# A change to a kernel

A Trainium2 kernel in Tile. Each change is traced through the code before it is run; then its result is given, and at the end why.

## The inputs

From the reference program:

~~~python
D_MODEL = 1024
BATCH = 1
SEQ = 512
DEPTH = 1
DEC_BATCH = 8
DEC_SEQ = 8
PAST_LEN = 4096
PAGE_SIZE = 128
N_MEM = 256
CONV_WIDTH = 3
D_CONV = D_MODEL
RWKV_HEAD = 64
RWKV_HEADS = D_MODEL // RWKV_HEAD
D_RWKV = RWKV_HEADS * RWKV_HEAD
DECAY_LORA = 64
ICL_LORA = 64
MEM_HEADS = 4
MEM_HEAD_DIM = D_MODEL // MEM_HEADS
D_MEM = MEM_HEADS * MEM_HEAD_DIM
N_BRANCH = 3
D_SHIFT = 3 * D_RWKV + DECAY_LORA + ICL_LORA
D_IN = 4 * D_CONV + D_SHIFT + D_RWKV + 2 * D_MEM + N_BRANCH * D_MODEL
NORM_EPS = 1e-6
GN_EPS = RWKV_HEAD * 1e-5
kernel_name = 'hybrid_shortconv_rwkv7_memxattn_step'
_first_inputs = setup_inputs
_narrow_inputs = setup_inputs
~~~

The reference program's inputs, by name, type and shape:

~~~text
x_prompt: float32 [1, 512, 1024]
x_sample: float32 [8, 8, 1024]
mem_prompt: float32 [1, 256, 1024]
cache_mem_k: float32 [1, 8, 256, 4, 256]
cache_mem_v: float32 [1, 8, 256, 4, 256]
state_conv: float32 [1, 8, 2, 1024]
state_shift: float32 [1, 8, 3200]
state_wkv: float32 [1, 8, 16, 64, 64]
norm_in: float32 [1, 1024]
w_in: float32 [1, 1024, 13440]
conv_w: float32 [1, 3, 1024]
conv_b: float32 [1, 1024]
shift_mu: float32 [1, 3200]
decay_w0: float32 [1, 1024]
decay_up: float32 [1, 64, 1024]
icl_a0: float32 [1, 1024]
icl_up: float32 [1, 64, 1024]
k_k: float32 [1, 1024]
k_a: float32 [1, 1024]
r_k: float32 [1, 16, 64]
ln_x_g: float32 [1, 1024]
ln_x_b: float32 [1, 1024]
norm_mem: float32 [1, 1024]
w_mem_kv: float32 [1, 1024, 2048]
w_branch: float32 [1, 3, 1024, 1024]
w_out: float32 [1, 1024, 1024]
norm_final: float32 [1024]
~~~

## The kernel

This version passes the check below. Parts that the changes do not touch are left out, as marked.

~~~python
from contextlib import ExitStack
import numpy as np
import concourse.bass as bass
import concourse.tile as tile
from concourse import mybir
from concourse._compat import with_exitstack
F32 = mybir.dt.float32
F32R = mybir.dt.float32r
AF = mybir.ActivationFunctionType
ALU = mybir.AluOpType
AX = mybir.AxisListType
PSUM = bass.MemoryType.PSUM
DRAM = bass.MemoryType.DRAM
TICK = [0]
KBUF = (7, 9)
KB = 2
WARM = 12
XS = (2, 3, 5, 6)
AH = 3
LK = 1
XL2 = 4
MLAG = 51
XLAG = 19
CB = 2
MANUAL = {mybir.EngineType.PE}
T = 576
HT = 288
CD = float(np.exp(-0.5))
PCOL = {}
# ... lines 30 to 35 left out
NPAR = _n
CCOL = {}
# ... lines 38 to 41 left out
NCONST = _n
WH, WB, WC, WG, WP, WGR, WQ, WGM, WM = 0, 8, 16, 24, 32, 57, 65, 73, (81, 89, 97)
def v3(t):
    return t.rearrange("p (h t) -> p h t", h=2)
def pr(t):
    return v3(t)[:, :, 0:256]
def sm(t):
    return v3(t)[:, :, 256:288]
def cs(c):
    return slice(c * 64, c * 64 + 64)
def c9(t):
    return t.rearrange("p (c t) -> p c t", t=64)
def f2(t, c):
    return t[:, c].rearrange("p n t -> p (n t)")
PARTS = ((slice(0, 256), 256), (slice(256, 576), 320))
@with_exitstack
def hybrid_step(ctx, tc, x_nat, x_t, mem_t, w_in, w_br, w_mk, w_mv, w_o, kc, vc, swkv,
# ... lines 59 to 61 left out
    V, S, G, TE, DMA = (nc.vector, nc.scalar, nc.gpsimd, nc.tensor, nc.sync)
    def tt(e, out, a, b, op):
        e.tensor_tensor(out=out, in0=a, in1=b, op=op)
    def stt(out, a, s, b, op0, op1):
        V.scalar_tensor_tensor(out=out, in0=a, scalar=s, in1=b, op0=op0, op1=op1)
    def act(out, in_, f=AF.Copy, **k):
        S.activation(out, in_, f, **k)
    ctx.enter_context(tc.manual_schedule(engines=MANUAL))
    cst = ctx.enter_context(tc.tile_pool(name="cst", bufs=1))
    wp = ctx.enter_context(tc.tile_pool(name="wp", bufs=2))
    keep = ctx.enter_context(tc.tile_pool(name="keep", bufs=1))
    drp = ctx.enter_context(tc.tile_pool(name="drp", bufs=2, space=DRAM))
    pm = ctx.enter_context(tc.tile_pool(name="pm", bufs=2, space=PSUM))
    psd = ctx.enter_context(tc.tile_pool(name="psd", bufs=2, space=PSUM))
    pch = ctx.enter_context(tc.tile_pool(name="pch", bufs=1, space=PSUM))
    NC1 = CCOL["init"][0]
    idt = cst.tile([128, 128], F32, name="idt")
    NX = NC1 - 128
    con = cst.tile([128, NX + 200 + 128 + T // 2], F32, name="con", tag="cx")
    par = cst.tile([128, NPAR], F32, name="par")
    DMA.dma_start(out=par, in_=par_d)
    def cc(n):
        a, b = CCOL[n]
        return con[:, a - 128:b - 128]
    def pc(n, j):
        a = PCOL[n][0] + j
        return par[:, a:a + 1]
    def pcs(n):
        a, b = PCOL[n]
        return par[:, a:b]
# ... lines 92 to 94 left out
    nhalf = cst.tile([128, 16], F32, name="nhalf")
# ... lines 96 to 100 left out
    omm = cst.tile([128, 25], F32, name="omm")
    V.tensor_scalar(omm, pcs("mu"), -1.0, 1.0, op0=ALU.mult, op1=ALU.add)
    w0h = cst.tile([128, 16], F32, name="w0h")
    a, b = PCOL["w0"][0], PCOL["a0"][1]
    V.tensor_scalar(w0h, par[:, a:b], 0.5, None, op0=ALU.mult)
    kah = cst.tile([128, 16], F32, name="kah")
    V.tensor_scalar(kah[:, 0:8], pcs("k_a"), 0.5, None, op0=ALU.mult)
    V.tensor_scalar(kah[:, 8:16], pcs("k_a"), -0.5, 1.0, op0=ALU.mult, op1=ALU.add)
    cvo = cst.tile([128, 8, 18], F32, name="cvo")
    sho = cst.tile([128, 25, 9], F32, name="sho")
    xh = keep.tile([128, 8, T], F32R, name="xh", tag="s1")
    xl = keep.tile([128, 8, T], F32R, name="xl", tag="s2")
    def inv_rms(tr, ntok, half, pool, ones, lags, out):
        nt = (ntok + 127) // 128
        sq = pool.tile([128, ntok], F32, name="sq")
        for k in range(8):
            t = pool.tile([128, ntok], F32, name="xn", bufs=2)
            act(sq if k == 0 else t, tr[k], AF.Square)
            if k:
                tt(V, sq, sq, t, ALU.add)
        yield lags[0]
        z = psd.tile([128, 512], F32, name="s")
        ss = pool.tile([128, nt], F32, name="ss")
        rs = pool.tile([128, nt], F32, name="rs%d" % nt)
        for i in range(nt):
            n = min(128, ntok - i * 128)
            TE.matmul(z[0:n, i:i + 1], sq[:, i * 128:i * 128 + n], ones[:, 0:1], start=True, stop=True)
        nf = ntok // 128
        for q in (slice(0, nf), slice(nf, nt))[:1 + (nt > nf)]:
            n = 128 if q.start == 0 else ntok - nf * 128
            V.tensor_scalar(ss[0:n, q], z[0:n, q], 1.0 / 1024, 1e-6, op0=ALU.mult, op1=ALU.add)
            tt(G, rs[0:n, q], ss[0:n, q], nhalf[0:n, q], ALU.pow)
        dgs = []
        for i in range(nt):
            n = min(128, ntok - i * 128)
            dg = pool.tile([128, 128], F32, name="dg%d" % i)
# ... lines 137 to 139 left out
        bc = [pch.tile([128, 512], F32, name=n) for n in "co"[:ntok // half]]
        for i in range(nt):
            n = min(128, ntok - i * 128)
            t0 = i * 128
            while t0 < i * 128 + n:
                h = t0 // half
                t1 = min(i * 128 + n, (h + 1) * half)
                TE.matmul(bc[h][:, t0 - h * half:t1 - h * half], ones[0:n],
                          dgs[i][0:n, t0 - i * 128:t1 - i * 128], start=True, stop=True)
                t0 = t1
        out += [rs, bc]
    lw = [cst.tile([128, 1024], F32R, name="lw%d" % i) for i in range(2)]
    up, dn = slice(0, 64), slice(64, 128)
    def stacks(out, a, b):
        act(out[0][up], a[up])
        act(out[1][dn], a[dn])
        act(out[0][dn], b[dn])
        act(out[1][up], b[up])
    def lora_weights(pool):
        for i in range(2):
            cols = slice(512 * i, 512 * i + 512)
            a, b = (pool.tile([128, 512], F32, name="lt", bufs=4) for _ in range(2))
            DMA.dma_start(out=a, in_=lora_d[:, cols])
            DMA.dma_start(out=b[up], in_=lora_d[dn, cols])
            DMA.dma_start(out=b[dn], in_=lora_d[up, cols])
            stacks([w[:, cols] for w in lw], a, b)
            for o, q in ((0, dn), (1, up)):
                tt(V, lw[o][q, cols], b[q], lw[o][q, cols].bitcast(F32), ALU.subtract)
    lo_eng = [G]
    nload = [0]
    def wload(src, pool=wp, bufs=(3, 3)):
        out = []
        for i in range(2):
            w = pool.tile([128, 512], F32, name="w", bufs=bufs[0])
            DMA.dma_start(out=w, in_=src[:, i * 512:i * 512 + 512])
            h = pool.tile([128, 512], F32R, name="wh", bufs=bufs[1])
            l = pool.tile([128, 512], F32R, name="wl", bufs=bufs[1])
            act(h, w)
            tt(lo_eng[nload[0] % len(lo_eng)], l, w, h.bitcast(F32), ALU.subtract)
            nload[0] += 1
            out.append((h, l))
        return out
    def mm(src, rh=None, rl=None, n=HT, ps=None, parts=None):
# ... lines 183 to 186 left out
        if ps is None:
            ps = pm.tile([128, 2, 512], F32, name="m")
        for k in range(8):
            h, l = parts[k // 4]
            f = slice(k % 4 * 128, k % 4 * 128 + 128)
            for i, (a, b) in enumerate(((h, rh), (h, rl), (l, rh))):
                for hf in range(nh):
# ... lines 194 to 198 left out
    def m3(ps):
        return ps[:, :, 0:HT]
    class Lane:
        def __init__(self):
            self.q, self.cur, self.wait = [], None, 0
        def busy(self):
            return self.cur is not None or bool(self.q)
        def step(self):
            if self.wait > 0:
                self.wait -= 1
                return
            if self.cur is None:
                if not self.q:
                    return
                self.cur = self.q.pop(0)
            try:
                self.wait = next(self.cur) or 0
            except StopIteration:
                self.cur, self.wait = None, 0
    chain_lane, post_lane, prep_lane, inv_lane, mrg_lane = (Lane() for _ in range(5))
    lanes = [chain_lane, post_lane, mrg_lane, inv_lane, prep_lane]
    def drive(main):
        for _ in main:
            TICK[0] += 1
            for ln in lanes:
                ln.step()
    SLOTS = ("s3", "s3c", "s3d", "s3b")
    with tc.tile_pool(name="xi", bufs=1) as xi:
        mtr = xi.tile([128, 8, 256], F32, name="mtr")
        trs = [keep.tile([128, 2, T], F32, name="tr", tag=t) for t in SLOTS]
        tr = [trs[k // 2][:, k % 2, :] for k in range(8)]
        ones = xi.tile([128, 128], F32, name="ones")
        V.memset(ones, 1.0)
        mh = xi.tile([128, 8, 256], F32R, name="mh")
        ml = xi.tile([128, 8, 256], F32R, name="ml")
        def mem():
            for k in range(8):
                g = pc("norm_mem", k)
                act(mh[:, k, :], mtr[:, k, :], scale=g)
                stt(ml[:, k, :], mtr[:, k, :], g, mh[:, k, :].bitcast(F32), ALU.mult, ALU.subtract)
        mrs, xrs = [], []
        kst = keep.tile([128, 8, 256], F32, name="kst", tag="s4")
        bcs = xi.tile([128, 256], F32, name="bcs")
        def mem_rms():
            yield from inv_rms([mtr[:, k, :] for k in range(8)], 256, 256, xi, ones, (MLAG, 8), mrs)
            act(bcs, mrs[1][0][:, 0:256])
        def norm_x():
            yield from inv_rms(tr, T, HT, xi, ones, (XLAG, XL2), xrs)
            for k in range(8):
                xn = xi.tile([128, T], F32, name="xn", bufs=2)
                for h in range(2):
                    stt(v3(xn)[:, h], v3(tr[k])[:, h], pc("norm_in", k), xrs[1][h][:, 0:HT], ALU.mult, ALU.mult)
                act(xh[:, k, :], xn)
                tt(V, xl[:, k, :], xn, xh[:, k, :].bitcast(F32), ALU.subtract)
        def kout(j, ps):
            while not mrs:
                yield 0
            tt(V, kst[:, j, :], ps[:, j % 2, 0:256], bcs, ALU.mult)
            if j % 4 == 3:
                S.dma_start(out=o_mk[j - 3:j + 1].rearrange("j p m -> p j m"), in_=kst[:, j - 3:j + 1, :])
        def ahead(n):
            if n < 8:
                nxt.append(wload(w_mk[n].rearrange("p k f -> p (k f)"), xi, KBUF))
            elif n < 16:
                nxt.append(wload(w_mv[n - 8], xi, KBUF))
        nxt = []
        def load_x(j):
            for i in range(4):
                if XS[i] == j:
                    DMA.dma_start(out=trs[i], in_=x_t[:, 2 * i:2 * i + 2])
                    if i == 3:
                        prep_lane.q.append(norm_x())
        def kv():
            z = psd.tile([128, 512], F32, name="s")
            for _ in range(WARM):
                TE.matmul(z[:, 0:128], ones, ones, start=True, stop=True)
            DMA.dma_start(out=mtr[:, 0], in_=mem_t[:, 0])
            ahead(0)
# ... lines 277 to 283 left out
            for j in range(8):
                if j % 2 == 0:
                    ps = pm.tile([128, 2, 512], F32, name="m")
# ... lines 287 to 290 left out
            pv = [pm.tile([128, 2, 512], F32, name="m") for _ in range(2)]
            for k in range(8):
# ... lines 293 to 300 left out
                for q in range(4):
                    t, n = (q // 2, q % 2) if k == 7 else (q % 2, q // 2)
                    h, l = parts[n]
                    ts = slice(t * 128, t * 128 + 128)
                    for i, (a, b) in enumerate(((mh, h), (mh, l), (ml, h))):
                        TE.matmul(pv[t][:, n, :], a[:, k, ts], b,
                                  start=(k == 0 and i == 0), stop=(k == 7 and i == 2))
                    yield
            for t in range(2):
                st = xi.tile([128, 1024], F32, name="vst")
# ... lines 311 to 317 left out
    def slots(tag, n):
        t = keep.tile([128, n, T], F32, name="t" + tag, tag=tag)
        return [t[:, j, :] for j in range(n)]
    yc = sum((slots(t, 2) for t in SLOTS[:3]), [])
    orw = slots("s4", 7)
    el = ctx.enter_context(tc.tile_pool(name="el", bufs=1, reuse_waits="tile"))
    def etile(tag, dt=F32, **k):
        return el.tile([128, T], dt, name="e" + tag, tag=tag, **k)
    QT = ("r", "k", "A", "B", "C", "D", "E1", "F")
    qt = []
    def queries():
        for j in range(8):
            ps = yield from mm(w_in[WQ + j])
            t = etile(QT[j])
            act(v3(t), m3(ps), scale=1.0 / 16)
            qt.append(t)
            yield "tile"
    with ExitStack() as rctx:
        shf = rctx.enter_context(tc.tile_pool(name="shf", bufs=1, reuse_waits="tile"))
        rw = rctx.enter_context(tc.tile_pool(name="rw", bufs=2, reuse_waits="tile"))
        cvp = rctx.enter_context(tc.tile_pool(name="cvp", bufs=1, reuse_waits="tile"))
        def shift(ps, idx, out, flat=True):
            E = shf.tile([128, 513 + 72], F32, name="E", tag="E")
# ... lines 341 to 343 left out
            act(E[:, 1:513].rearrange("p (h t) -> p h t", h=2), ps[:, :, 0:256], scale=mu)
            act(Es[:, :, 0:1], shp[:, idx, :].unsqueeze(2), scale=mu)
            for hf in range(2):
                act(Es[:, 4 * hf:4 * hf + 4, 1:9],
# ... lines 348 to 352 left out
            if flat:
                out = c9(out)
                stt(out[:, 0:8].rearrange("p (h c) t -> p h (c t)", h=2), ps[:, :, 0:256], om,
                    E[:, 0:512].rearrange("p (h t) -> p h t", h=2), ALU.mult, ALU.add)
            for hf in range(2):
                if not flat:
                    stt(out[:, 4 * hf:4 * hf + 4], c9(ps[:, hf, 0:256]), om,
                        c9(E[:, 256 * hf:256 * hf + 256]), ALU.mult, ALU.add)
                stt(out[:, 8, 32 * hf:32 + 32 * hf].rearrange("p (b t) -> p b t", t=8),
                    ps[:, hf, 256:288].rearrange("p (b t) -> p b t", t=8), om,
                    Es[:, 4 * hf:4 * hf + 4, 0:8], ALU.mult, ALU.add)
        def conv(j):
            U = cvp.tile([128, 514 + 80], F32, name="U")
# ... lines 366 to 369 left out
            c = cvp.tile([128, T], F32, name="c")
# ... lines 371 to 384 left out
            def up(i):
                return U[:, i:i + 512].rearrange("p (h t) -> p h t", h=2)
            def us(i, hf):
                return Us[:, 4 * hf:4 * hf + 4, i:i + 8]
            def ys(hf):
                return v3(y)[:, hf, 256:288].rearrange("p (b t) -> p b t", t=8)
# ... lines 391 to 394 left out
            for i in (1, 2):
                stt(pr(y), up(i), w[i], pr(y), ALU.mult, ALU.add)
                for hf in range(2):
                    stt(ys(hf), us(i, hf), w[i], ys(hf), ALU.mult, ALU.add)
            yield "tile"
            ps = yield from mm(w_in[WB + j])
# ... lines 401 to 403 left out
            th = cvp.tile([128, T], F32, name="c")
            act(v3(th), m3(ps), AF.Tanh, scale=0.5)
            stt(v3(th), v3(th), 1.0, m3(ps), ALU.add, ALU.mult)
            tt(G, y, y, th, ALU.mult)
            yield "tile"
        lxt = keep.tile([128, 2, T], F32R, name="lx", tag="s3b")
        lx = [lxt[:, i, :] for i in range(2)]
        xlo = [keep.tile([128, T], F32R, name="xlo", tag="s4b"),
               rw.tile([128, T], F32R, name="xlo1", bufs=1)]
        blkr = rw.tile([128, 128], F32R, name="blkr", bufs=1)
        def lora():
            act(blkr, cc("blk"))
            ps = yield from mm(w_in[WP + 24])
            lor, swp = etile("A"), etile("B")
            shift(ps, 24, lor)
            act(lor[up], lor[up], AF.Tanh)
            S.dma_start(out=swp[dn], in_=lor[up])
            S.dma_start(out=swp[up], in_=lor[dn])
            stacks(lx, lor, swp)
            for o, (a, b) in enumerate(((lor, swp), (swp, lor))):
                tt(V, xlo[o][up], a[up], lx[o][up].bitcast(F32), ALU.subtract)
                tt(V, xlo[o][dn], b[dn], lx[o][dn].bitcast(F32), ALU.subtract)
        sb = rw.tile([128, 2, 128], F32, name="sb", bufs=1)
        G.memset(sb, 0.0)
        zini = rw.tile([108, 352], F32, name="zini", bufs=1)
        S.dma_start(out=zini, in_=const_d[0:108, NC1:NC1 + 352])
        osb = []
        for i in range(2):
            t = rw.tile([128, 5, 2, 64], F32, name="osb%d" % i, bufs=1)
            G.memset(t[64:128, 4], 0.0)
            osb.append(t)
        sel8 = cc("sel").unsqueeze(2).to_broadcast([128, 8, 64])
        def stile():
            return psd.tile([128, 512], F32, name="s")
# ... lines 438 to 442 left out
        HOPU = 6
        HOP = 6
        READY = 56
        INVS = 2
        def proj(p, i):
            ps = yield from mm(w_in[WP + 8 * i + p])
            if i < 2:
                t = etile("rk"[i])
                shift(ps, 8 * i + p, t)
            else:
                t = fvas[p]
                shift(ps, 8 * i + p, t[:, :, 0, :], flat=False)
            got[p, i] = t
        got, fvas = {}, {}
        def prep(p):
            r, k = got[p, 0], got[p, 1]
            fs = slice(p * 128, p * 128 + 128)
            A = etile("A")
            B = etile("B")
            C = etile("C")
            D = etile("D")
            E1 = etile("E1")
            F = etile("F")
            R = etile("R")
            for o, t in ((0, A), (1, B)):
                for hs, n in PARTS:
                    z = stile()
                    TE.matmul(z[:, :n], lw[o][:, fs], lx[o][:, hs], start=True, stop=False)
                    TE.matmul(z[:, :n], lw[o][:, fs], xlo[o][:, hs], start=False, stop=True)
                    act(t[:, hs], z[:, :n], AF.Tanh, scale=0.5, bias=w0h[:, 8 * o + p:8 * o + p + 1])
                yield 5
            act(R, k, AF.Square, scale=pc("k_k", p))
            V.tensor_scalar(A, A, 1.0, None, op0=ALU.add)
            V.tensor_tensor_scan(out=D, data0=rst, data1=A, initial=0.0, op0=ALU.mult, op1=ALU.add)
            yield 5
            tt(V, A, D, A, ALU.subtract)
            act(C, D, AF.Exp, scale=-CD / 2)
            yield 3
            act(D, D, AF.Exp, scale=CD / 2)
            act(F, k, scale=pc("k_k", p))
            act(E1, B, AF.Identity, scale=kah[:, p:p + 1], bias=kah[:, 8 + p:9 + p])
            yield 3
            tt(V, E1, E1, k, ALU.mult)
            act(A, A, AF.Exp, scale=-CD / 2)
            z = stile()
            for c in range(9):
                TE.matmul(z[64:128, 2 * c:2 * c + 2], R[:, cs(c)], cc("blk")[:, 0:128:64], start=True, stop=True)
            rn = rw.tile([128, 9, 2], F32, name="rn", bufs=3)
            rn2 = rn[64:128].rearrange("p c h -> p (c h)")
            V.tensor_scalar(rn2, z[64:128, 0:18], 2.0, 2e-12, op0=ALU.mult, op1=ALU.add)
            V.reciprocal(rn2, rn2)
            yield 5
            while moved[0] < p - 1 or done[0] < p - 1:
                yield 0
            fkb = rw.tile([128, 9, 2, 64], F32, name="fkb", bufs=2)
            fva = fvas[p] = rw.tile([128, 9, 3, 64], F32, name="fva", bufs=2)
            tt(V, fkb[:, :, 0, :], c9(E1), c9(D), ALU.mult)
            tt(G, fva[:, :, 2, :], c9(r), c9(C), ALU.mult)
            tt(V, fva[:, :, 1, :], c9(F), c9(A), ALU.mult)
            tt(V, F, F, D, ALU.mult)
            stt(fkb[:, :, 1, :], c9(B), 1.0, c9(F), ALU.add, ALU.mult)
            pcl = rw.tile([128, 16], F32, name="pcl")
            G.tensor_copy(pcl[:, 0:8], C[:, 0:512].rearrange("p (c t) -> p c t", t=64)[:, :, 63])
            G.tensor_copy(pcl[:, 8:16], C[:, 512:576].rearrange("p (c t) -> p c t", t=8)[:, :, 7])
            yield 8
            def ar(c):
                return fva[:, c, 1:3, :].rearrange("p n t -> p (n t)")
            msk = rw.tile([128, 2, 9, 128], F32, name="msk")
            hr = [slice(64 * h, 64 * h + 64) for h in range(2)]
            for g in range(2):
                zs = [stile(), stile()]
                for i in range(4):
                    c = 4 * g + i
                    for h in range(2):
                        TE.matmul(zs[h][:, i * 128:i * 128 + 128], f2(fkb, c)[hr[h]], ar(c)[hr[h]],
                                  start=True, stop=True)
                for h in range(2):
                    tt(V, msk[:, h, 4 * g:4 * g + 4, :], zs[h].rearrange("p (c t) -> p c t", c=4),
                       cc("mgp").unsqueeze(1).to_broadcast([128, 4, 128]), ALU.mult)
                yield 6
            fks = f2(fkb, 8)
            zs = [stile(), stile()]
            for h in range(2):
                TE.matmul(zs[h][:, 0:128], fks[hr[h]], ar(8)[hr[h]], start=True, stop=True)
            for h in range(2):
                tt(V, msk[:, h, 8, :], zs[h][:, 0:128], cc("mgs"), ALU.mult)
            for h in range(2):
                for e, a in ((V, 0), (G, 64)):
                    mh_ = msk[64:128, h, :, a:a + 64]
                    tt(e, mh_, mh_, rn[64:128, :, h:h + 1].to_broadcast([64, 9, 64]), ALU.mult)
            scr = drp.tile([36, 32, 32], F32, name="scr")
            sco = drp.tile([36, 33, 32], F32, name="sco")
            mu_ = msk.rearrange("p h c t -> p (h c) t")
            for bl in range(2):
                q0 = 64 + 32 * bl
                S.dma_start(out=scr[18 * bl:18 * bl + 18].rearrange("u s t -> s u t"),
                            in_=mu_[q0:q0 + 32, :, 32 * bl:32 * bl + 32])
            while inv_lane.busy():
                yield 0
            nin = rw.tile([108, 32, 32], F32, name="nin", bufs=1)
            for q in range(3):
                S.dma_start(out=nin[36 * q:36 * q + 36], in_=scr)
            want[0] = p + 1
            inv_lane.q.append(invert(p, msk, mu_, nin, sco, fkb, fva, pcl, rn))
            while (p, 2) not in got:
                yield 0
            stt(E1, E1, pc("r_k", p), r, ALU.mult, ALU.mult)
            eh, el_ = etile("R", F32R), etile("A", F32R)
# ... lines 551 to 553 left out
            if p == 7:
                orw.extend(slots("s4b", 1))
            for hs, n in PARTS:
                z = stile()
                TE.matmul(z[:, :n], blkr, eh[:, hs], start=True, stop=False)
                TE.matmul(z[:, :n], blkr, el_[:, hs], start=False, stop=True)
                h = int(n > 256)
                tt(V, pr(orw[p])[:, h].rearrange("p (c t) -> p c t", t=64),
# ... lines 562 to 566 left out
        def invert(p, msk, mu_, nin, sco, fkb, fva, pcl, rn):
            yield 28
            zp = pch.tile([128, 512], F32, name="c")
            Z = zp[0:108, 0:352].rearrange("p (m k) -> p m k", k=32)
            tmp = rw.tile([108, 11 * 32], F32, name="tmp", bufs=1)
            act(zp[0:108, 0:352], zini)
            for j in range(31):
                nm, nk = j // 3 + 1, 31 - j
                tv = tmp[:, 0:nm * nk].rearrange("p (m k) -> p m k", k=nk)
                tt(V, tv, Z[:, 0:nm, j:j + 1].to_broadcast([108, nm, nk]),
                   nin[:, j:j + 1, j + 1:32].to_broadcast([108, nm, nk]), ALU.mult)
                tt(V, Z[:, 0:nm, j + 1:32], Z[:, 0:nm, j + 1:32], tv, ALU.subtract)
                if j % INVS == INVS - 1:
# ... lines 580 to 585 left out
            for bl in range(2):
                q0 = 64 + 32 * bl
                S.dma_start(out=mu_[q0:q0 + 32, :, 32 * bl:32 * bl + 32],
                              in_=sco[18 * bl:18 * bl + 18, 0:32, :].rearrange("u s t -> s u t"))
            mrg_lane.q.append(merge(p, msk, fkb, fva, pcl, rn, TICK[0] + READY))
        def merge(p, msk, fkb, fva, pcl, rn, ready):
            fks = f2(fkb, 8)
            chk = [None] * 9
            vu = [None] * 9
            def move(g):
                z = stile()
                for i in range(4):
                    TE.transpose(z[:, i * 128:i * 128 + 128], f2(fkb, 4 * g + i), ident)
                t = rw.tile([128, 4, 128], F32, name="chk%d" % g, bufs=1)
                chunk_rows(t, z.rearrange("p (c t) -> p c t", c=4), slice(4 * g, 4 * g + 4))
                chk[4 * g:4 * g + 4] = [t[:, i, :] for i in range(4)]
                yield 5
                z = stile()
                for i in range(4):
                    TE.transpose(z[:, i * 128:i * 128 + 128],
                                 fva[:, 4 * g + i, 0:2, :].rearrange("p n t -> p (n t)"), ident)
                t = rw.tile([128, 4, 128], F32, name="vu%d" % g, bufs=1)
                act(t, z.rearrange("p (c t) -> p c t", c=4))
                vut[g] = t
                vu[4 * g:4 * g + 4] = [t[:, i, :] for i in range(4)]
            def chunk_rows(out, z, cl):
                act(out[0:64], z[0:64])
                n = cl.stop - cl.start
                tt(V, out[64:128].rearrange("p c (h t) -> p c h t", h=2),
                   z[64:128].rearrange("p c (h t) -> p c h t", h=2),
                   rn[64:128, cl, :].unsqueeze(3).to_broadcast([64, n, 2, 64]), ALU.mult)
            def wy(cl):
                n = len(cl)
                za, zw = stile(), stile()
                for i, c in enumerate(cl):
                    for h in range(2):
                        hs = slice(h * 64, h * 64 + 64)
                        TE.matmul(za[64:128, i * 128 + h * 64:i * 128 + h * 64 + 64], msk[0:64, h, c, 0:64],
                                  vu[c][0:64, hs], start=True, stop=True)
                        TE.matmul(zw[64 * h:64 * h + 64, i * 64:i * 64 + 64], vu[c][64:128, hs],
                                  msk[64:128, h, c, 0:64], start=True, stop=True)
                yt = el.tile([128, n, 128], F32, name="yt", tag="v", bufs=2)
                act(yt[64:128], za[64:128, 0:128 * n].rearrange("p (c t) -> p c t", c=n))
                if n == 4:
                    V.tensor_copy(fva[:, cl[0]:cl[0] + 4, 1, :], zw[:, 0:256].rearrange("p (c t) -> p c t", t=64))
                else:
                    V.tensor_copy(rws[:, 0, :], zw[:, 0:64])
                yield 5
                z = stile()
                for i, c in enumerate(cl):
                    for h in range(2):
                        hs = slice(h * 64, h * 64 + 64)
                        TE.matmul(z[64:128, i * 128 + h * 64:i * 128 + h * 64 + 64], msk[64:128, h, c, 0:64],
                                  yt[64:128, i, hs], start=True, stop=True)
                act(vut[cl[0] // 4][64:128], z[64:128, 0:128 * n].rearrange("p (c t) -> p c t", c=n))
                for c in cl:
                    ys[c] = True
            ys = [None] * 9
            vut = [None] * 3
            rws = rw.tile([128, 2, 64], F32, name="rws", bufs=1)
            while prog[0] < 9 * (p - 1) + 4 or (p, 2) not in got:
                yield 0
            yield from move(0)
            while TICK[0] < ready:
                yield 0
            t1 = el.tile([128, 16, 32], F32, name="t1", tag="v", bufs=2)
            for h in range(2):
                V.transpose(t1[64:96, 8 * h:8 * h + 8, :], msk[64:96, h, 0:8, 0:32])
            yield 4
            z = stile()
            for u in range(16):
                h, c = u // 8, u % 8
                TE.matmul(z[96:128, u * 32:u * 32 + 32], msk[64:96, h, c, 32:64], t1[64:96, u, :],
                          start=True, stop=True)
            act(t1[96:128], z[96:128].rearrange("p (u t) -> p u t", u=16))
            yield 5
            z = stile()
            for u in range(16):
                h, c = u // 8, u % 8
                TE.matmul(z[64:96, u * 32:u * 32 + 32], t1[96:128, u, :], msk[96:128, h, c, 32:64],
                          start=True, stop=True)
            for h in range(2):
                V.tensor_copy(msk[64:96, h, 0:8, 32:64],
                              z[64:96, h * 256:h * 256 + 256].rearrange("p (u t) -> p u t", u=8))
            yield 7
            yield from wy([0, 1, 2, 3])
            chain_lane.q.append(chain(p, msk, fva, chk, vu, ys, rws, pcl))
            while prog[0] < 9 * (p - 1) + 8:
                yield 0
            yield from move(1)
            yield 5
            yield from wy([4, 5, 6, 7])
            while snew[0] < p:
                yield 0
            z = stile()
            TE.transpose(z[:, 0:128], fks, ident)
            TE.transpose(z[:, 128:256], fva[:, 8, 0:2, :].rearrange("p n t -> p (n t)"), ident)
            t = rw.tile([128, 2, 128], F32, name="chs", bufs=1)
            z = z[:, 0:256].rearrange("p (c t) -> p c t", c=2)
            chunk_rows(t[:, 0:1], z[:, 0:1], slice(8, 9))
            act(t[:, 1], z[:, 1])
            G.tensor_copy(rws[:, 1, :], fva[:, 8, 2, :])
            chk[8] = t[:, 0, :]
            vu[8] = t[:, 1, :]
            vut[2] = t[:, 1:2]
            yield 6
            yield from wy([8])
            moved[0] = p + 1
        def chain(p, msk, fva, chk, vu, ys, rws, pcl):
            zsb = rw.tile([128, 2, 64], F32, name="zsb", bufs=1)
            def sample_s0():
                z = stile()
                z3 = z[:, 0:128].rearrange("p (n t) -> p n t", n=2)
                for b in range(8):
                    for h in range(2):
                        rows = slice(64 * h, 64 * h + 64)
                        TE.matmul(z3[rows, :, 8 * b:8 * b + 8], S0[rows, cs(b)], rws[rows, :, 8 * b:8 * b + 8],
                                  start=True, stop=True)
                act(zsb, z3)
            ob = osb[p % 2]
            for c in range(9):
                while ys[c] is None:
                    yield 0
                if c == 4:
                    while snew[0] < p:
                        yield 0
                    S0 = rw.tile([128, 512], F32, name="S0", bufs=1)
# ... lines 713 to 720 left out
                if c == g0:
                    po = pch.tile([128, 512], F32, name="o")
                cols = slice((c - g0) * 128, (c - g0) * 128 + 128)
                if c:
                    TE.matmul(po[:, cols], wr.rearrange("p n t -> p (n t)"), cur, start=(c == g0),
                              stop=False, skip_group_check=True)
                    tt(V, vu[c][64:128], po[0:64, cols], vu[c][64:128], ALU.add)
                if 0 < c < 8:
                    act(nxt, cur, scale=pcl[:, c:c + 1])
                yield HOPU
                last = c == 8 or c % 2 == 1
                if last:
                    n = c + 1 - g0
                    for i in range(n):
                        for h in range(2):
                            TE.matmul(po[64:128, i * 128 + h * 64:i * 128 + h * 64 + 64], msk[:, h, g0 + i, 64:128],
                                      vu[g0 + i][:, h * 64:h * 64 + 64], start=False,
                                      stop=(c == 8 and h == 1), skip_group_check=True)
                if c < 8:
                    ps = po[:, 256 + (c - g0) * 128:384 + (c - g0) * 128]
                    TE.matmul(ps, chk[c], vu[c], start=(c == 0), stop=(c % 2 == 1), skip_group_check=True)
                    for h in range(2):
                        rows = slice(64 * h, 64 * h + 64)
                        d = nxt[rows, h * 64:h * 64 + 64]
                        b = ps[rows, h * 64:h * 64 + 64]
                        if c:
                            stt(d, b, pcl[rows, c:c + 1], d, ALU.mult, ALU.add)
                        else:
                            V.tensor_scalar(d, b, pcl[rows, c:c + 1], None, op0=ALU.mult)
# ... lines 750 to 754 left out
            for h in range(2):
                rows = slice(64 * h, 64 * h + 64)
                S.dma_start(out=o_wp[p, rows, :], in_=sb[rows, 0, h * 64:h * 64 + 64])
            done[0] = p + 1
            post_lane.q.append(post(p, S0, vu[8], chk[8], pcl))
        def post(p, S0, vu8, chk8, pcl):
            ms = [rw.tile([128, 8, 64], F32, name="mb", tag="mb", bufs=1),
                  el.tile([128, 8, 64], F32, name="mb1", tag="v", bufs=2)]
            for h in range(2):
                tt(G, ms[h], vu8[:, h * 64:h * 64 + 64].unsqueeze(1).to_broadcast([128, 8, 64]), sel8, ALU.mult)
            yield 17
            z = stile()
            for h in range(2):
                TE.matmul(z[64 * h:64 * h + 64], chk8[:, h * 64:h * 64 + 64], ms[h].rearrange("p b v -> p (b v)"),
                          start=True, stop=True)
            tt(V, S0, z, S0, ALU.add)
            snew[0] = p + 1
            tt(G, S0.rearrange("p (b v) -> p b v", b=8), S0.rearrange("p (b v) -> p b v", b=8),
               pcl[:, 8:16].unsqueeze(2).to_broadcast([128, 8, 64]), ALU.mult)
            S.dma_start(out=o_ws[p], in_=S0)
            ob = osb[p % 2]
            of = ob.rearrange("p c h v -> p (c h) v")
            st = rw.tile([128, 3, 10], F32, name="st", bufs=1)
            V.tensor_reduce(st[:, 0, :], of, axis=AX.X, op=ALU.add)
            V.tensor_scalar(st[:, 0, :], st[:, 0, :], 1.0 / 64, None, op0=ALU.mult)
            tt(G, of, of, st[:, 0, :].unsqueeze(2).to_broadcast([128, 10, 64]), ALU.subtract)
            yield 1
            sq = rw.tile([128, 10, 64], F32, name="sq", tag="mb", bufs=1)
            act(sq, of, AF.Square)
            V.tensor_reduce(st[:, 1, :], sq, axis=AX.X, op=ALU.add)
            G.tensor_scalar(st[:, 1, :], st[:, 1, :], 1.0 / 64, 64e-5, op0=ALU.mult, op1=ALU.add)
            tt(G, st[:, 2, :], st[:, 1, :], nhalf[:, 0:10], ALU.pow)
            yield 12
            tt(G, of, of, st[:, 2, :].unsqueeze(2).to_broadcast([128, 10, 64]), ALU.mult)
            yield 15
            sq2 = ob.rearrange("p c h v -> p c (h v)")
            z = stile()
            for i in range(4):
                TE.transpose(z[:, i * 128:i * 128 + 128], sq2[:, i, :], ident)
            gn = shf.tile([128, T], F32, name="gn", tag="E")
            act(pr(gn), z.rearrange("p (h t) -> p h t", h=2), AF.Identity, scale=pc("ln_g", p), bias=pc("ln_b", p))
            z = stile()
            TE.transpose(z[:, 0:128], sq2[:, 4, :], ident)
            act(sm(gn), z[:, 0:64].rearrange("p (h t) -> p h t", h=2), AF.Identity, scale=pc("ln_g", p), bias=pc("ln_b", p))
            tt(G, orw[p], orw[p], gn, ALU.add)
        def rwkv_main():
            yield from lora()
            n = [0, 0]
            def filler():
                for j in range(8):
                    while j >= 6 and want[0] < 8:
                        yield
                        yield "tile"
                    yield from conv(j)
                yield from queries()
            cg = filler()
            more = True
            while True:
                p = n[0] // 2
                if n[1] in fvas:
# ... lines 815 to 821 left out
                elif more:
                    more = False
                    for x in cg:
                        if x == "tile":
                            more = True
                            break
                        yield
# ... lines 829 to 833 left out
    S.dma_start(out=o_conv, in_=cvo)
    S.dma_start(out=o_shift, in_=sho)
    late = ctx.enter_context(tc.tile_pool(name="late", bufs=1, reuse_waits="tile"))
    acc = late.tile([128, 8, T], F32, name="acc")
    def split(ys):
        yh = late.tile([128, 8, T], F32R, name="yh", tag="yh")
        yl = late.tile([128, 8, T], F32R, name="yl", tag="yl")
        for k in range(8):
            act(yh[:, k, :], ys[k])
            tt(V, yl[:, k, :], ys[k], yh[:, k, :].bitcast(F32), ALU.subtract)
        return yh, yl
    def branch(i, yh, yl, first=False, merged=None):
        for j in range(8):
# ... lines 847 to 850 left out
            if first:
                stt(v3(acc[:, j, :]), v3(th), 1.0, m3(ps), ALU.add, ALU.mult)
                continue
            stt(v3(th), v3(th), 1.0, m3(ps), ALU.add, ALU.mult)
            if merged is None:
                tt(G, acc[:, j, :], acc[:, j, :], th, ALU.add)
            else:
                mgh, mgl = merged
                tt(G, th, acc[:, j, :], th, ALU.add)
                act(mgh[j], th, scale=0.5)
                stt(mgl[:, j, :], th, 0.5, mgh[j].bitcast(F32), ALU.mult, ALU.subtract)
    parts = split(yc)
    kvt = []
    def load_kv(h, tag):
        t = keep.tile([128, 2, 2, 256], F32, name="kv", tag=tag)
        DMA.dma_start(out=t[:, 0], in_=o_mk[2 * h:2 * h + 2].rearrange("j p m -> p j m"))
        DMA.dma_start(out=t[:, 1], in_=o_mv[:, h * 256:h * 256 + 256].rearrange("(i p) f -> p i f", p=128))
        kvt.append(t)
    for h in range(3):
        load_kv(h, SLOTS[h])
    kvl = keep.tile([128, 2, 2, 256], F32R, name="kvl", tag=SLOTS[3])
    def stile():
        return psd.tile([128, 512], F32, name="s")
    with ExitStack() as actx:
        wk = actx.enter_context(tc.tile_pool(name="wk", bufs=2, reuse_waits="tile"))
        def softmax(z):
            mx = wk.tile([128, 2, 2], F32, name="mx")
            zz = z.rearrange("p (i m) -> p i m", i=2)
            V.tensor_reduce(mx[:, 0, :], zz, axis=AX.X, op=ALU.max, negate=True)
            pe = el.tile([128, 2, 256], F32, name="pe", tag="R")
            for i in range(2):
                act(pe[:, i, :], zz[:, i, :], AF.Exp, bias=mx[:, 0, i:i + 1], accum_out=mx[:, 1, i:i + 1])
            rc = wk.tile([128, 2], F32, name="rc")
            V.reciprocal(rc, mx[:, 1, :])
            tt(G, pe, pe, rc.unsqueeze(2).to_broadcast([128, 2, 256]), ALU.mult)
            return pe
        turn = [0]
        def halves(hi, lo, x):
            act(hi, x)
            tt(V, lo, x, hi.bitcast(F32), ALU.subtract)
        ql = cst.tile([128, 2, 512], F32R, name="ql", tag="cx")
# ... lines 892 to 894 left out
        def split_qk(h):
            for d in range(2):
                halves(qh[:, d].rearrange("p (h t) -> p h t", h=2), ql[:, d].rearrange("p (h t) -> p h t", h=2),
                       pr(qt[2 * h + d]))
            halves(kh, kvl[:, 0], kvt[h][:, 0])
        def three(out, terms):
            n = 3 * len(terms)
            for i, (a, b) in enumerate((x, y) for (xh_, xl_), (yh_, yl_) in terms
                                       for x, y in ((xh_, yh_), (xh_, yl_), (xl_, yh_))):
                TE.matmul(out, a, b, start=(i == 0), stop=(i == n - 1))
        def attend_prompt():
# ... lines 906 to 908 left out
            for h in range(4):
# ... lines 910 to 913 left out
                ph = wk.tile([128, 2, 4, 128], F32R, name="ph", bufs=1)
                pl = wk.tile([128, 2, 4, 128], F32R, name="pl", bufs=1)
                for g in range(2):
                    z = stile()
                    for i in range(2):
                        t = g * 256 + i * 128
# ... lines 920 to 926 left out
                    yield 22
                    z = stile()
                    for i in range(2):
                        for mt in range(2):
# ... lines 931 to 933 left out
                    z = z.rearrange("p (m i t) -> p m i t", m=2, i=2)
                    gs = slice(2 * g, 2 * g + 2)
                    act(ph[:, :, gs, :], z)
                    tt(V, pl[:, :, gs, :], z, ph[:, :, gs, :].bitcast(F32), ALU.subtract)
# ... lines 938 to 940 left out
                for d in range(2):
                    z = stile()
                    fs = slice(d * 128, d * 128 + 128)
                    three(z, [((vh[:, mt, fs], vl[:, mt, fs]),
                               (ph[:, mt].rearrange("p i t -> p (i t)"), pl[:, mt].rearrange("p i t -> p (i t)")))
# ... lines 946 to 948 left out
        qb = wk.tile([128, 8, 8, 32], F32, name="qb", bufs=1)
# ... lines 950 to 955 left out
        def attend_sample():
            def cache(src):
                t = wk.tile([128, 1024], F32, name="kb", bufs=KB)
                DMA.dma_start(out=t, in_=src)
                return t
            nxt = [cache(kc[0, 0]), cache(kc[0, 1])]
            yield 41
            zs = pch.tile([128, 512], F32, name="c")
            for n in range(16):
# ... lines 965 to 968 left out
                for b in range(4):
                    TE.matmul(zs[32 * b:32 * b + 32, g * 256:g * 256 + 256], qb[:, j, 4 * g + b, :],
                              kb[:, b, :], start=(j == 0), stop=(j == 7))
                yield 9
# ... lines 973 to 975 left out
            turn[0] = 1
            pe = softmax(zs)
            yield 13
            z = stile()
            for g in range(2):
                for mt in range(2):
# ... lines 982 to 993 left out
            zo = pch.tile([128, 512], F32, name="o")
# ... lines 995 to 1008 left out
            so = el.tile([128, 2, 2, 128], F32, name="so", tag="R")
            act(so.rearrange("p g d f -> p (g d f)"), zo)
            yield 6
            z = stile()
            for g in range(2):
                for d in range(2):
# ... lines 1015 to 1020 left out
        def first():
            yield from branch(0, *parts, first=True)
            while chain_lane.busy() or post_lane.busy():
                yield
        drive(first())
    def gate(w, ys):
        for j in range(8):
            ps = yield from mm(w_in[w + j])
            th = etile("v", bufs=2)
            act(v3(th), m3(ps), AF.Tanh, scale=0.5)
            stt(v3(th), v3(th), 1.0, m3(ps), ALU.add, ALU.mult)
            stt(ys[j], th, 0.5, ys[j], ALU.mult, ALU.mult)
    drive(gate(WGM, qt))
# ... lines 1034 to 1036 left out
    fin = ctx.enter_context(tc.tile_pool(name="fin", bufs=1, reuse_waits="tile"))
    mgl = fin.tile([128, 8, T], F32R, name="mgl")
# ... lines 1039 to 1041 left out
    def wout(n, lag):
        def place(pool, *parts):
            r = []
            for tag, m in parts:
                t = pool.tile([128, m, 512], F32R, name="wo" + tag, tag=tag)
                r += [t[:, i, :] for i in range(m)]
            return r
# ... lines 1049 to 1053 left out
        for k in range(8):
            w = wp.tile([128, 512], F32, name="w", bufs=3)
# ... lines 1056 to 1063 left out
    res = keep.tile([128, 4, 1024], F32, name="res", tag="s1")
    DMA.dma_start(out=res, in_=x_nat[0:512, :].rearrange("(i p) f -> p i f", p=128))
    re2 = keep.tile([128, 4, 1024], F32, name="re2", tag="s2")
# ... lines 1067 to 1069 left out
    fs_ = fin.tile([128, 5, 5], F32, name="fs_")
    for hf in range(2):
        h, l = wo[hf]
        for i in range(5):
# ... lines 1074 to 1078 left out
            for q, (c0, c1) in enumerate(((0, 256), (256, 512)) if last else ((0, 512),)):
                ps = pm.tile([128, 2, 512], F32, name="m")
                for k in range(8):
                    for m, (a, b) in enumerate(((mgh[k], h), (mgh[k], l), (mgl[:, k, :], h))):
                        TE.matmul(ps[0:n, 0, 0:c1 - c0], a[:, i * 128:i * 128 + n], b[k][:, c0:c1],
                                  start=(k == 0 and m == 0), stop=(k == 7 and m == 2))
                hs = slice(hf * 512 + c0, hf * 512 + c1)
                tt(V, y[:, hs], ps[0:n, 0, 0:c1 - c0], y[:, hs], ALU.add)
                act(ot[:, hs], y[:, hs], AF.Square, scale=1.0 / 32, accum_out=f[:, hf + q:hf + q + 1])
                if hf:
                    tt(V, y[:, hs], y[:, hs], nfb[0:n, hs], ALU.mult)
                else:
                    V.tensor_scalar(f[:, 0:1], f[:, 0:1], 1e-6, None, op0=ALU.add)
                    tt(G, y[:, hs], y[:, hs], nfb[0:n, hs], ALU.mult)
            if hf:
                if last:
                    tt(G, f[:, 0:1], f[:, 0:1], f[:, 1:2], ALU.add)
                tt(G, f[:, 3:4], f[:, 0:1], f[:, hf + q:hf + q + 1], ALU.add)
                tt(G, f[:, 4:5], f[:, 3:4], nhalf[0:n, 0:1], ALU.pow)
# ... lines 1098 to 1103 left out
    def put(n, a):
        lo, hi = CCOL[n]
        c[:a.shape[0], lo:hi] = a.reshape(a.shape[0], -1)
    put("ident", np.eye(128, dtype=np.float32))
    s, t = np.meshgrid(np.arange(64), np.arange(64), indexing="ij")
    for n, same in (("mgp", np.ones((64, 64), bool)), ("mgs", (s // 8) == (t // 8))):
# ... lines 1110 to 1121 left out
def _tok(xp_, xs_):
    p = xp_.reshape(2, 256, -1)
    s = xs_.reshape(2, 32, -1)
    return np.concatenate([p, s], axis=1).reshape(T, -1)
def _feat(a, k):
    a = a.reshape(a.shape[:-1] + (k, 128))
    return np.moveaxis(np.moveaxis(a, -1, 0), -1, 1)
def kernel(**inputs):
    import concourse.bacc as bacc
    from concourse.bass_utils import run_bass_kernel_spmd
    I = {k: np.asarray(v) for k, v in inputs.items()}
    xt = _tok(I["x_prompt"], I["x_sample"])
    mem = I["mem_prompt"][0]
    def tiles(w):
        n = w.shape[1] // 128
        return w.reshape(8, 128, n, 128).transpose(2, 1, 0, 3)
# ... lines 1138 to 1162 left out
    for n in arrays:
        arrays[n] = np.ascontiguousarray(arrays[n])
        args.append(nc.dram_tensor(n + "_in", arrays[n].shape, mybir.dt.from_np(arrays[n].dtype), kind="ExternalInput").ap())
    for n, s in outs.items():
        args.append(nc.dram_tensor(n, s, F32, kind="ExternalOutput").ap())
# ... lines 1168 to 1170 left out
    R = {n: np.asarray(r[n]).reshape(s) for n, s in outs.items()}
# ... lines 1172 to 1187 left out
~~~

## The check

Each version is built for the chip and then run in the instruction-level simulator with its race detector on. The run must end, and the outputs must be finite and agree with the reference within bounds. A version can fail by a data race, a semaphore race, a deadlock, NaN or inf, wrong values, a read of memory that it has not written, or a refusal by the build. The simulator fills memory that was never written with NaN and refuses most reads of bytes that still belong to an earlier tile. Tile gives a tile its slot at its first write; tiles of one tag take their slots in the order in which the code first writes them, while other ready work may be reordered; a deadlock over slots is found when the kernel is built.

## Change 1, to the kernel above

~~~diff
--- before.py
+++ after.py
@@ -486,10 +486,14 @@
             act(A, A, AF.Exp, scale=-CD / 2)
             z = stile()
             for c in range(9):
-                TE.matmul(z[64:128, 2 * c:2 * c + 2], R[:, cs(c)], cc("blk")[:, 0:128:64], start=True, stop=True)
+                q = 64 * (c % 2)
+                TE.matmul(z[q:q + 64, 2 * c:2 * c + 2], R[:, cs(c)], cc("blk")[:, 0:128:64], start=True, stop=True)
             rn = rw.tile([128, 9, 2], F32, name="rn", bufs=3)
             rn2 = rn[64:128].rearrange("p c h -> p (c h)")
-            V.tensor_scalar(rn2, z[64:128, 0:18], 2.0, 2e-12, op0=ALU.mult, op1=ALU.add)
+            zc = z[:, 0:18].rearrange("p (c h) -> p c h", h=2)
+            for q in range(2):
+                V.tensor_scalar(rn[64:128, q:9:2, :], zc[64 * q:64 * q + 64, q:9:2, :], 2.0, 2e-12,
+                                op0=ALU.mult, op1=ALU.add)
             V.reciprocal(rn2, rn2)
             yield 5
             while moved[0] < p - 1 or done[0] < p - 1:
@@ -521,11 +525,11 @@
                        cc("mgp").unsqueeze(1).to_broadcast([128, 4, 128]), ALU.mult)
                 yield 6
             fks = f2(fkb, 8)
-            zs = [stile(), stile()]
+            z = stile()
             for h in range(2):
-                TE.matmul(zs[h][:, 0:128], fks[hr[h]], ar(8)[hr[h]], start=True, stop=True)
-            for h in range(2):
-                tt(V, msk[:, h, 8, :], zs[h][:, 0:128], cc("mgs"), ALU.mult)
+                TE.matmul(z[:, h * 128:h * 128 + 128], fks[hr[h]], ar(8)[hr[h]], start=True, stop=True)
+            tt(V, msk[:, :, 8, :], z[:, 0:256].rearrange("p (h t) -> p h t", h=2),
+               cc("mgs").unsqueeze(1).to_broadcast([128, 2, 128]), ALU.mult)
             for h in range(2):
                 for e, a in ((V, 0), (G, 64)):
                     mh_ = msk[64:128, h, :, a:a + 64]
@@ -617,15 +621,17 @@
             def wy(cl):
                 n = len(cl)
                 za, zw = stile(), stile()
+                hr = [slice(64 * h, 64 * h + 64) for h in range(2)]
+                def heads(z, h):
+                    return z[hr[h], 0:64 * n].rearrange("p (c t) -> p c t", c=n)
                 for i, c in enumerate(cl):
+                    ts = slice(i * 64, i * 64 + 64)
                     for h in range(2):
-                        hs = slice(h * 64, h * 64 + 64)
-                        TE.matmul(za[64:128, i * 128 + h * 64:i * 128 + h * 64 + 64], msk[0:64, h, c, 0:64],
-                                  vu[c][0:64, hs], start=True, stop=True)
-                        TE.matmul(zw[64 * h:64 * h + 64, i * 64:i * 64 + 64], vu[c][64:128, hs],
-                                  msk[64:128, h, c, 0:64], start=True, stop=True)
+                        TE.matmul(za[hr[h], ts], msk[0:64, h, c, 0:64], vu[c][0:64, hr[h]], start=True, stop=True)
+                        TE.matmul(zw[hr[h], ts], vu[c][64:128, hr[h]], msk[64:128, h, c, 0:64], start=True, stop=True)
                 yt = el.tile([128, n, 128], F32, name="yt", tag="v", bufs=2)
-                act(yt[64:128], za[64:128, 0:128 * n].rearrange("p (c t) -> p c t", c=n))
+                for h in range(2):
+                    act(yt[64:128, :, hr[h]], heads(za, h))
                 if n == 4:
                     V.tensor_copy(fva[:, cl[0]:cl[0] + 4, 1, :], zw[:, 0:256].rearrange("p (c t) -> p c t", t=64))
                 else:
@@ -634,10 +640,10 @@
                 z = stile()
                 for i, c in enumerate(cl):
                     for h in range(2):
-                        hs = slice(h * 64, h * 64 + 64)
-                        TE.matmul(z[64:128, i * 128 + h * 64:i * 128 + h * 64 + 64], msk[64:128, h, c, 0:64],
-                                  yt[64:128, i, hs], start=True, stop=True)
-                act(vut[cl[0] // 4][64:128], z[64:128, 0:128 * n].rearrange("p (c t) -> p c t", c=n))
+                        TE.matmul(z[hr[h], i * 64:i * 64 + 64], msk[64:128, h, c, 0:64],
+                                  yt[64:128, i, hr[h]], start=True, stop=True)
+                for h in range(2):
+                    act(vut[cl[0] // 4][64:128, :, hr[h]], heads(z, h))
                 for c in cl:
                     ys[c] = True
             ys = [None] * 9
@@ -653,20 +659,22 @@
                 V.transpose(t1[64:96, 8 * h:8 * h + 8, :], msk[64:96, h, 0:8, 0:32])
             yield 4
             z = stile()
+            def group(u):
+                q, n = 32 * (u % 4), 32 * (u // 4)
+                return z[q:q + 32, n:n + 32]
             for u in range(16):
                 h, c = u // 8, u % 8
-                TE.matmul(z[96:128, u * 32:u * 32 + 32], msk[64:96, h, c, 32:64], t1[64:96, u, :],
-                          start=True, stop=True)
-            act(t1[96:128], z[96:128].rearrange("p (u t) -> p u t", u=16))
+                TE.matmul(group(u), msk[64:96, h, c, 32:64], t1[64:96, u, :], start=True, stop=True)
+            for q in range(4):
+                act(t1[96:128, q:16:4, :], z[32 * q:32 * q + 32, 0:128].rearrange("p (n t) -> p n t", n=4))
             yield 5
             z = stile()
             for u in range(16):
                 h, c = u // 8, u % 8
-                TE.matmul(z[64:96, u * 32:u * 32 + 32], t1[96:128, u, :], msk[96:128, h, c, 32:64],
-                          start=True, stop=True)
-            for h in range(2):
-                V.tensor_copy(msk[64:96, h, 0:8, 32:64],
-                              z[64:96, h * 256:h * 256 + 256].rearrange("p (u t) -> p u t", u=8))
+                TE.matmul(group(u), t1[96:128, u, :], msk[96:128, h, c, 32:64], start=True, stop=True)
+            for q in range(4):
+                V.tensor_copy(msk[64:96, :, q:8:4, 32:64],
+                              z[32 * q:32 * q + 32, 0:128].rearrange("p (h n t) -> p h n t", h=2, n=2))
             yield 7
             yield from wy([0, 1, 2, 3])
             chain_lane.q.append(chain(p, msk, fva, chk, vu, ys, rws, pcl))
~~~

### Trace

1. The hunks, in order.
- Hunk 1, `prep`: the nine norm matmuls alternate between partitions 0:64 and 64:128 of one tag "s" tile `z`; two `tensor_scalar` reads fill `rn[64:128]`.
- Hunk 2, `prep`: the two chunk-8 head matmuls move from two tiles `zs[0]`, `zs[1]` into one tile `z`, columns 0:128 and 128:256; one `tt` writes `msk[:, :, 8, :]`.
- Hunk 3, `wy`: `za` takes head h at partitions `hr[h]`, columns `ts`; two `act` reads into `yt`. `zw` is only renamed.
- Hunk 4, `wy`: the second `z` gets the same layout; two `act` writes into `vut`.
- Hunk 5, `merge`: sixteen 32×32 products are spread over four quadrants by `group(u)`, twice; four `act` and four `tensor_copy` evacuate them.
No semaphore is written by hand; the kernel traces under `tc.manual_schedule(engines=MANUAL)` with `MANUAL = {mybir.EngineType.PE}`.

2. Hunk 1, writes. c=0: q=0, `z[0:64, 0:2]`. c=1: q=64, `z[64:128, 2:4]`. c=4: `z[0:64, 8:10]`. c=8: `z[0:64, 16:18]`. Both operands, `R[:, cs(c)]` and `cc("blk")[:, 0:128:64]`, span all 128 partitions, so every matmul has row position 0 and only the column tile changes. Do writes from different column tiles into one bank collide? The Trainium skill, page "PSUM — Partial Sum Buffer", states that column tiles may use one bank together on disjoint partitions. Each matmul has `start=True, stop=True`, which clears bits and leaves data, so earlier columns survive.

3. Hunk 1, reads. q=0: `rn[64:128, 0:9:2]` from `zc[0:64, 0:9:2]`, c = 0, 2, 4, 6, 8, shape [64, 5, 2]. q=1: `rn[64:128, 1:9:2]` from `zc[64:128, 1:9:2]`, c = 1, 3, 5, 7, shape [64, 4, 2]. These are exactly the written cells. All nine chunks of `rn2` are filled before `V.reciprocal(rn2, rn2)`. The q=0 read moves partitions 0:64 of PSUM to 64:128 of SBUF; it has one tensor input, so the rule on two SBUF inputs with different start partitions does not apply, and both starts are multiples of 32. Values match the old version.

4. Hunk 2, writes. `hr = [slice(64 * h, 64 * h + 64) for h in range(2)]`. h=0: stationary `fks[0:64]`, moving `ar(8)[0:64]`, K=64, row position 0, output `z[:, 0:128]`. h=1: `fks[64:128]` and `ar(8)[64:128]`, row position 64, output `z[:, 128:256]`. `fks` has 2×64 = 128 columns, so both outputs cover all 128 partitions, all four quadrants. `stile()` gives [128, 512] fp32, which is 2048 bytes per partition, one bank. The first write takes bytes 0 to 511, the second 512 to 1023, of the same bank and the same quadrants.

5. Does anything order those two writes? They are adjacent on TensorE. The second reads `fkb` and `fva`, which neither matmul writes, and the outputs share no bytes, so no data dependency lies between them. Tile gives two TensorE instructions queue order only. The Trainium skill, page "TensorE: Matmul & The Clock Gate", states that matmuls start and end in program order, yet those in distinct row groups run concurrently, a few nanoseconds apart. The PSUM page states that different row tiles cannot use one bank at the same time, that software has to synchronise them, and that a collision was measured at four or more fp32 columns per matmul; here each writes 128. The removed line `zs = [stile(), stile()]` was what separated them, since two live tiles never share a bank. The loop just above keeps that form for g = 0, 1. This is a PSUM bank conflict, present in every `prep(p)` from p=0.

6. Hunk 2, read. Output `msk[:, :, 8, :]` is [128, 2, 128]; the PSUM input is `z[:, 0:256]` as [128, 2, 128], fully written; the broadcast of `cc("mgs")` is [128, 2, 128]. One input from PSUM, on VectorE, is legal. The values would be the same as before if the writes landed intact.

7. Hunk 3. n=4, i=0: `za[0:64, 0:64]` for h=0 and `za[64:128, 0:64]` for h=1; i=3: columns 192:256. n=1: columns 0:64. All `za` matmuls take operands from partitions 0:64, one row tile; all `zw` matmuls from 64:128, into another tile and bank, as before. `heads(za, h)` reads `za[hr[h], 0:64n]` as [64, n, 64] into `yt[64:128, :, hr[h]]`, so `yt[64:128, i, 64h + t]` gets chunk i, head h, which the old column `i*128 + h*64 + t` held. Both halves of `yt[64:128]` are written before hunk 4 reads them.

8. Hunk 4. Operands `msk[64:128, ...]` and `yt[64:128, ...]` share row position 64 throughout; outputs alternate column tiles 0 and 64. `vut[g]` is [128, 4, 128], and `vut[2] = t[:, 1:2]` is [128, 1, 128], so `[64:128, :, hr[h]]` matches [64, n, 64] for n=4 and n=1. The two `act` calls sit on one engine, so no second reader enters the bank.

9. Hunk 5, first half. u=0: `z[0:32, 0:32]`; u=5: `z[32:64, 32:64]`; u=15: `z[96:128, 96:128]`. All operands start at partition 64 with K=32, a single row tile. The read for q takes `z[32q:32q+32, 0:128]`, blocks n = 0..3, which are u = 4n + q, into `t1[96:128, q:16:4]`, indices q, q+4, q+8, q+12. They agree. `group` looks up `z` at call time, so after the second `z = stile()` it addresses the new tile.

10. Hunk 5, second half. Operands start at partition 96, again one row tile. Block `u // 4` = 2h + n gives u = 8h + 4n + q, hence head h and c = 4n + q. The destination `msk[64:96, :, q:8:4, 32:64]` has c = q, q+4, shape [32, 2, 2, 32]. Check with q=1, h=1, n=1: u=13, c=5, columns 96:128, and `group(13)` is `z[32:64, 96:128]`. The mapping holds.

11. Space and slots. Tag "s" has `bufs=2`; hunk 2 asks for one tile in place of two, and the other hunks keep their counts. No SBUF tile grows, so neither a space refusal nor a slot deadlock follows. Parts of `prep` and `invert` are left out; none of the deciding lines is among them.

12. Weighing. Hunks 1, 3, 4 and 5 relocate results across column tiles, with every read matched to a write. Hunk 2 puts row tiles 0 and 64 back to back into one bank over all quadrants with no wait between them, on every schedule, first at p=0. A build refusal of a partition-shifted copy is a lesser possibility. The forecast is a PSUM bank conflict reported as a data race.

Verdict before the run: it fails with a data race (chance of passing: 12 in 100).

### Result

The version failed with a data race.

~~~text
PsumBankConflict: PSUM bank conflict (core 0): PE WRITE(s_1325) and the earlier PE WRITE(s_1325) both use PSUM bank 4, partitions 0-31, and nothing orders them: the earlier instruction is PE instruction #605 and engine PE is only synchronized with PE instructions through #589. PSUM collision: two Tensor Engine matmuls from different row tiles (stationary operands at SBUF partitions 0 and 64, tiling mode 64x128) write the same PSUM bank quadrant (partitions 0-127 and 0-127) without ordering. The PE array runs different row tiles of one tiling mode concurrently; on trn2 this is NRT error 1004 (PSUM_COLLISION) at 4 or more fp32 columns per matmul and silently wrong sums at 1-2 columns.
Prior Instruction I-1326 :  PE Matmult wait:S[DVE_49]>=133 out=[dt.float32@s_1325_set:[[512, 128], [1, 128]]] in=[dt.float32@fva_1218_set+1600:[[1728, 64], [1, 128]], dt.float32@fkb_1217_set+1024:[[1152, 64], [1, 128]]] start_tensor_calc=True stop_tensor_calc=True tile_size=(64, 128) tile_position=(0, 0) 
Current Instruction I-1327 :  PE Matmult out=[dt.float32@s_1325_set+128:[[512, 128], [1, 128]]] in=[dt.float32@fva_1218_set+112192:[[1728, 64], [1, 128]], dt.float32@fkb_1217_set+74752:[[1152, 64], [1, 128]]] start_tensor_calc=True stop_tensor_calc=True tile_size=(64, 128) tile_position=(64, 0)  update:S[PE_49]+=16
~~~

## Trying a fix

Step 5 found this fault: I-1326 at tile_position (0, 0) and I-1327 at (64, 0) are the h=0 and h=1 matmuls of hunk 2, both into `s_1325`, bank 4, unordered. The repair must give each row tile its own PSUM tile again, which takes back hunk 2 alone.

~~~diff
--- before.py
+++ after.py
@@ -526,9 +526,9 @@
                 yield 6
             fks = f2(fkb, 8)
-            z = stile()
+            zs = [stile(), stile()]
             for h in range(2):
-                TE.matmul(z[:, h * 128:h * 128 + 128], fks[hr[h]], ar(8)[hr[h]], start=True, stop=True)
-            tt(V, msk[:, :, 8, :], z[:, 0:256].rearrange("p (h t) -> p h t", h=2),
-               cc("mgs").unsqueeze(1).to_broadcast([128, 2, 128]), ALU.mult)
+                TE.matmul(zs[h][:, 0:128], fks[hr[h]], ar(8)[hr[h]], start=True, stop=True)
+            for h in range(2):
+                tt(V, msk[:, h, 8, :], zs[h][:, 0:128], cc("mgs"), ALU.mult)
             for h in range(2):
                 for e, a in ((V, 0), (G, 64)):
~~~

The two heads again write separate live tiles of tag "s", hence separate banks, as in the passing kernel, and the tile count returns to the passing one. The other hunks keep one row tile per PSUM tile: row 0 or 64 in `wy`, 64 then 96 in `merge`. The remaining risk is a fault the first one hid, such as a partition-shifted evacuation refused or a conflict in the first use of `group`. Chance of passing: 85 in 100.

The patched version passed the check.

The run confirms that with hunk 2 taken back the version passes with hunks 1, 3, 4 and 5 in place; the patched version was not run on a chip, and no run tested any one of those hunks by itself. Separate tiles are one repair and not the only one, as "must" in the try has it: a wait of the second matmul for the completion of the first would order the two writes as well. The patch cures the fault: each row tile writes its own bank again. It gives up hunk 2's single tile and its single `tt` into `msk[:, :, 8, :]`. The printed lines show no other place to mend.

## Why change 1 failed

The deciding rule is in the Trainium skill, page "PSUM — Partial Sum Buffer", and in the message: matmuls from different row tiles of one tiling mode run concurrently and must not write one bank quadrant unsynchronised, even in disjoint columns. Before the change, `zs = [stile(), stile()]` protected these lines, since two live tiles take different banks. A chip would be harmed (not run): each matmul writes 128 fp32 columns, and both sources give error 1004 from 4 columns up.

The trace in hindsight. Step 5 decided it, on the shapes of step 4. The patched version keeps the relocations of hunks 1, 3, 4 and 5, so the doubt of step 12 about a build refusal of the partition-shifted copies is settled for the build and the simulator; on a chip they are not run. Step 11 noted left-out parts of `prep` and `invert` and did not rest on them.

When a change merges two PSUM tiles into one bank, compare the start partitions of the operands of the matmuls that write it: unsynchronised matmuls from different row tiles of one tiling mode must not share a bank quadrant, even with disjoint columns.
